# A change to a kernel

A Trainium2 kernel in Tile for eight cores. Each change is traced through the code before it is run; then its result is given, and at the end why.

## The inputs

From the reference program:

~~~python
D_MODEL = 1024
BATCH = 1
SEQ = 512
DEPTH = 2
N_A_LAYERS = DEPTH // 2
N_B_LAYERS = DEPTH - N_A_LAYERS
SSM_EXPAND = 2
D_INNER = SSM_EXPAND * D_MODEL
SSM_HEAD_DIM = 64
SSM_HEADS = D_INNER // SSM_HEAD_DIM
SSM_GROUPS = 4
SSM_HEADS_PER_GROUP = SSM_HEADS // SSM_GROUPS
SSM_STATE = 128
SSM_CONV = 4
SSM_CHUNK = 128
SSM_CONV_DIM = D_INNER + 2 * SSM_GROUPS * SSM_STATE
SSM_IN_DIM = D_INNER + SSM_CONV_DIM + SSM_HEADS
ATT_HEAD_DIM = 64
ATT_HEADS = D_MODEL // (2 * ATT_HEAD_DIM)
ATT_V_DIM = 2 * ATT_HEAD_DIM
ATT_BLOCK = 128
K_DIM = ATT_HEADS * 2 * ATT_HEAD_DIM
V_TOTAL = ATT_HEADS * ATT_V_DIM
NUM_BUCKETS = 32
MAX_DISTANCE = 128
FFN_DIM = 256 * ((8 * D_MODEL // 3 + 255) // 256)
FFN_CONV = 3
EPS = 1e-6
kernel_name = 'yoco_mamba2_diffattn_convffn'
~~~

The reference program's inputs, by name, type and shape, before any split over the cores:

~~~text
x: bfloat16 [1, 512, 1024]
ssm_ln_g: bfloat16 [1, 1024]
ssm_in_w: bfloat16 [1, 1024, 5152]
ssm_conv_w: bfloat16 [1, 4, 3072]
ssm_conv_b: bfloat16 [1, 3072]
ssm_dt_bias: bfloat16 [1, 32]
ssm_a_log: bfloat16 [1, 32]
ssm_d: bfloat16 [1, 32]
ssm_norm_g: bfloat16 [1, 2048]
ssm_out_w: bfloat16 [1, 2048, 1024]
kv_ln_g: bfloat16 [1024]
kv_w: bfloat16 [1024, 2048]
k_norm_g: bfloat16 [64]
rel_bias: bfloat16 [32, 8]
attn_ln_g: bfloat16 [1, 1024]
q_w: bfloat16 [1, 1024, 1024]
q_norm_g: bfloat16 [1, 64]
lam_vecs: bfloat16 [1, 4, 64]
subln_g: bfloat16 [1, 128]
attn_out_w: bfloat16 [1, 1024, 1024]
ffn_ln_g: bfloat16 [2, 1024]
ffn_up_w: bfloat16 [2, 1024, 5632]
ffn_conv_w: bfloat16 [2, 3, 5632]
ffn_conv_b: bfloat16 [2, 5632]
ffn_down_w: bfloat16 [2, 2816, 1024]
~~~

## The kernel

This version passes the check below.

~~~python
import math
import numpy as np
import concourse.bass as bass
import concourse.tile as tile
from concourse import mybir
BF = mybir.dt.bfloat16
H = mybir.dt.float16
F32 = mybir.dt.float32
I32 = mybir.dt.int32
A = mybir.ActivationFunctionType
M = mybir.AluOpType
X = mybir.AxisListType.X
C8 = ("core_a", "core_b", "hbm")
GROUPS = [list(range(8))]
EPS = 1e-6
LAM_INIT = 0.8 - 0.6 * math.exp(-0.3)
MAGIC = float(0x5F3759DF)
NEG = -30000.0
NCH = 2
TC = 512 // NCH
TS = TC // 8
NB = TC // 128
FT = [(0, 128), (128, 128), (256, 96)]
def input_shard_spec():
    return {
        "ssm_out_w": (None, C8, None),
        "ssm_norm_g": (None, C8),
        "ssm_dt_bias": (None, C8),
        "ssm_a_log": (None, C8),
        "ssm_d": (None, C8),
        "rel_bias": (None, C8),
        "q_w": (None, None, C8),
        "attn_out_w": (None, C8, None),
        "ffn_down_w": (None, C8, None),
    }
def _bucket(dist):
    n = np.maximum(dist, 0)
    nf = np.maximum(n, 1).astype(np.float32)
    large = 16 + (np.log(nf / np.float32(16)) / np.float32(math.log(8.0)) * np.float32(16)).astype(np.int32)
    return np.where(n < 16, n, np.minimum(large, 31))
def _constants():
    i = np.arange(128)
    ident = np.eye(128, dtype=np.float16)
    triu = (i[:, None] <= i[None, :]).astype(np.float16)
    maskgt = (i[:, None] > i[None, :]).astype(np.float16)
    ones = np.ones((128, 128), np.float16)
    blk = (i[:, None] // 64 == i[None, :] // 64).astype(np.float16)
    c16 = np.concatenate([ident, triu, maskgt, ones, blk], axis=1)
    m = np.arange(384)
    dist = 255 - m
    oh = np.zeros((32, 384), np.float16)
    oh[_bucket(dist), m] += 1
    oh[31, :] -= 1
    oh[:, dist < 0] = 0
    rowmask = np.where(dist < 0, NEG, 0.0).astype(np.float16)
    pad = np.zeros((128, 768), np.float16)
    pad[:32, :384] = oh
    pad[:, 384:] = rowmask[None]
    return np.concatenate([c16, pad], axis=1)
def kernel(tc: tile.TileContext, ins: dict, outs: list) -> None:
    nc = tc.nc
    V, S, P, T = nc.vector, nc.scalar, nc.gpsimd, nc.tensor
    E = mybir.EngineType
    out = outs[0]
    pid = nc.sync.partition_id()
    cdram = nc.inline_tensor(_constants(), name="kconst")
    with tc.sbuf_pool(name="wt", bufs=1) as wp, tc.sbuf_pool(name="wk", bufs=2) as kp, tc.psum_pool(
        name="ps", bufs=1
    ) as pp, tc.tile_pool(name="dr", bufs=1, space=bass.MemoryType.DRAM) as dp, tc.manual_schedule(
        engines={E.PE, E.DVE, E.Activation, E.SP}
    ):
        def mm(name):
            return pp.tile([128, 512], F32, name=name, tag="mm", bufs=4)
        def sx(name, shape=(128, 512), dtype=F32):
            return pp.tile(list(shape), dtype, name=name, tag="sx", bufs=4)
        def bc(ap, shape):
            return ap.to_broadcast(shape)
        def wload(dst, src):
            nc.sync.dma_start(out=dst, in_=src.rearrange("(k p) c -> p k c", p=128))
        xt = wp.tile([NCH * TS, 1024], BF, name="xt")
        nc.sync.dma_start(
            out=xt[:], in_=ins["x"][0].rearrange("(c r t) d -> r c t d", c=NCH, r=8)[bass.ds(pid, 1)].rearrange(
                "o c t d -> (o c) t d"
            )
        )
        kc = wp.tile([128, 1408], H, name="kc")
        nc.scalar.dma_start(out=kc[:, 0:640], in_=cdram[:, 0:640])
        ident, triu, maskgt, ones, blk = (kc[:, j * 128:(j + 1) * 128] for j in range(5))
        onehot, rowmask = kc[0:32, 640:1024], kc[:, 1024:1408]
        g0t = wp.tile([8, 128], BF, name="g0t")
        nc.scalar.dma_start(out=g0t[:], in_=ins["ssm_ln_g"][0].rearrange("(k p) -> k p", p=128))
        win = wp.tile([128, 8, 772], BF, name="win")
        gpo = (pid // 2) * 128
        ssm_in = ins["ssm_in_w"][0]
        pr = wp.tile([128, 704], BF, name="pr")
        V.memset(pr[:], 0.0)
        epst = wp.tile([128, 1], F32, name="epst")
        V.memset(epst[:], EPS)
        cw, cb = ins["ssm_conv_w"][0], ins["ssm_conv_b"]
        bv = wp.tile([128, 12], BF, name="bv")
        for j, nm in enumerate(("ssm_dt_bias", "ssm_a_log", "ssm_d")):
            P.dma_start(out=bv[:, 4 * j:4 * j + 4], in_=ins[nm][0:1, :].to_broadcast([128, 4]))
        gt = wp.tile([37, 128], BF, name="gt")
        def grow(r0, n, src):
            P.dma_start(out=gt[r0:r0 + n, :], in_=src)
        grow(0, 16, ins["ffn_ln_g"].rearrange("l (k p) -> (l k) p", p=128))
        grow(32, 2, ins["ssm_norm_g"][0].rearrange("(k p) -> k p", p=128))
        grow(16, 8, ins["kv_ln_g"][:].rearrange("(k p) -> k p", p=128))
        grow(24, 8, ins["attn_ln_g"][0].rearrange("(k p) -> k p", p=128))
        grow(34, 1, ins["subln_g"][:, :])
        for h in range(2):
            P.dma_start(out=gt[35:36, 64 * h:64 * h + 64], in_=ins["q_norm_g"][0:1, :])
            P.dma_start(out=gt[36:37, 64 * h:64 * h + 64], in_=ins["k_norm_g"][:].unsqueeze(0))
        wload(win[:, :, 768:772], ssm_in[:, bass.ds(pid * 4 + 5120, 4)])
        wload(win[:, :, 512:640], ssm_in[:, bass.ds(gpo + 4096, 128)])
        for q, n, src in ((0, 4, cw), (4, 1, cb)):
            nc.sync.dma_start(
                out=pr[q:q + n, 352:608].rearrange("k (h c) -> k h c", h=2),
                in_=src[:, 2048:3072].rearrange("k (h c) -> k h c", h=2)[:, :, bass.ds(gpo, 128)],
            )
            nc.sync.dma_start(out=pr[q:q + n, 0:256], in_=src[:, bass.ds(pid * 256, 256)])
        wload(win[:, :, 640:768], ssm_in[:, bass.ds(gpo + 4608, 128)])
        wload(win[:, :, 256:512], ssm_in[:, bass.ds(pid * 256 + 2048, 256)])
        gate_n = [0]
        def gate(ap):
            gate_n[0] += 1
            t = wp.tile([1, 16], H, name=f"gate{gate_n[0]}")
            nc.sync.dma_start(out=t[:], in_=ap)
        wup, wdn = [None, None], [None, None]
        def load_ffn(l):
            u = wp.tile([128, 8, 704], BF, name=f"wup{l}")
            for h in range(2):
                wload(u[:, :, 352 * h:352 * h + 352], ins["ffn_up_w"][l][:, bass.ds(pid * 352 + 2816 * h, 352)])
            d = wp.tile([128, 3, 1024], BF, name=f"wdn{l}")
            dw = ins["ffn_down_w"][l]
            nc.sync.dma_start(out=d[:, 0:2, :], in_=dw[0:256, :].rearrange("(k p) c -> p k c", p=128))
            nc.sync.dma_start(out=d[0:96, 2, :], in_=dw[256:352, :])
            wup[l] = u
            wdn[l] = d
        wout = wp.tile([128, 2, 1024], BF, name="wout")
        wqkvh = wp.tile([128, 8, 384], H, name="wqkvh")
        wouth = wp.tile([128, 2, 1024], H, name="wouth")
        wo = wp.tile([128, 1024], BF, name="wo")
        lv = wp.tile([128, 4, 64], BF, name="lv")
        rb = wp.tile([32, 1], BF, name="rb")
        idb = wp.tile([128, 128], BF, name="idb")
        V.tensor_copy(idb[:], ident)
        S.preload_act_table_set("natural_log_exp_and_others")
        spare = []
        def fill(n=1):
            for _ in range(min(n, len(spare))):
                spare.pop(0)()
        pend = []
        def flush():
            while pend:
                pend.pop(0)()
        def table(name):
            S.preload_act_table_set(name)
        LNEXP, SILU = "natural_log_exp_and_others", "silu_and_others"
        def rsqrt(v, shape, name):
            y = kp.tile(shape, F32, name=name + "y")
            a = kp.tile(shape, F32, name=name + "a")
            V.tensor_scalar(y[:].bitcast(I32), v.bitcast(I32), -0.5, MAGIC, M.mult, M.add)
            for _ in range(2):
                V.tensor_tensor(a[:], y[:], y[:], M.mult)
                V.scalar_tensor_tensor(a[:], a[:], -0.5, v, M.mult, M.mult)
                V.scalar_tensor_tensor(y[:], a[:], 1.5, y[:], M.add, M.mult)
                flush()
            return y
        def rsqrt_act(v, shape, name, dtype=F32, **kw):
            y = kp.tile(shape, F32, name=name + "l", bufs=1)
            S.activation(y[:], v, A.Ln, **kw)
            z = kp.tile(shape, dtype, name=name + "e", bufs=1)
            S.activation(z[:], y[:], A.Exp, scale=-0.5)
            return z
        g0p = sx("g0p", (128, 8), BF)
        T.transpose(g0p[:], g0t[:], idb[0:8, 0:8])
        g0 = wp.tile([128, 8], F32, name="g0")
        V.tensor_copy(g0[:], g0p[:])
        xp = sx("xp", (128, 8, NCH * TS), BF)
        for k in range(8):
            T.transpose(xp[:, k, :], xt[:, k * 128:(k + 1) * 128], idb[0:NCH * TS, 0:NCH * TS])
        xres = [wp.tile([128, 8, TS], F32, name=f"xres{c}") for c in range(NCH)]
        xalls = [None] * NCH
        xgs = [None] * NCH
        sqs = [None] * NCH
        def norm1(c, gain):
            xr = xres[c]
            sq = kp.tile([128, 8, TS], BF, name="sq")
            S.activation(sq[:], xr[:], A.Square)
            xg = xr
            if gain is not None:
                xg = kp.tile([128, 8, TS], F32, name="xg")
                P.tensor_tensor(xg[:], xr[:], bc(gain.unsqueeze(2), [128, 8, TS]), M.mult)
            sqs[c], xgs[c] = sq, xg
        def norm2(c, act=False):
            sq, xg = sqs[c], xgs[c]
            ss = sx("ss")
            for k in range(8):
                T.matmul(ss[:, :TS], ones, sq[:, k, :], start=k == 0, stop=k == 7)
            if act:
                r = rsqrt_act(ss[:, :TS], [128, TS], "nr", bias=epst[:], scale=1.0 / 1024)
            else:
                v = kp.tile([128, TS], F32, name="nv")
                V.tensor_scalar(v[:], ss[:, :TS], 1.0 / 1024, EPS, M.mult, M.add)
                r = rsqrt(v[:], [128, TS], "nr")
            xh = kp.tile([128, 8, TS], H, name="xh")
            V.tensor_tensor(xh[:], xg[:], bc(r[:].unsqueeze(1), [128, 8, TS]), M.mult)
            xall = kp.tile([128, 8, 8, TS], H, name="xall")
            with tc.collective(replica_groups=GROUPS, shared_outs=[xall[:]], sems=1, stream=c) as cc:
                inc = cc.remote_dma_broadcast_einops(
                    xall[:].rearrange("p r k t -> p r (k t)"),
                    xh[:].rearrange("p k t -> p (k t)"),
                    remote_sem=cc.sems[0],
                    repeat="R p f -> S p R f",
                )
                cc.wait_inc(cc.sems[0], inc, acquire=[xall[:]])
            xalls[c] = xall
        recs = [None] * NCH
        def exchange(c, snd, width, dtype):
            rec = kp.tile([128, 8, width], dtype, name="rec", tag="rec")
            with tc.collective(replica_groups=GROUPS, shared_outs=[rec[:]], sems=1, stream=c) as cc:
                inc = cc.remote_dma_broadcast_einops(
                    rec[:], snd[:], remote_sem=cc.sems[0], rearrange="R p S f -> S p R f"
                )
                cc.wait_inc(cc.sems[0], inc, acquire=[rec[:]])
            recs[c] = rec
        def project(snd, lhs, rhs):
            n = len(rhs)
            def part(ps, dd, ks):
                for j in range(2):
                    for k in ks:
                        T.matmul(ps[:, j * TC:(j + 1) * TC], lhs(k, 2 * dd + j), rhs[k], start=k == 0, stop=k == n - 1)
            def put(eng, ps, dd, j0, j1):
                o = snd[:, :, (2 * dd + j0) * TS:(2 * dd + j1) * TS].rearrange("p s (j t) -> p j s t", t=TS)
                i = ps[:, j0 * TC:j1 * TC].rearrange("p (j s t) -> p j s t", s=8, t=TS)
                if eng is S:
                    S.copy(o, i)
                else:
                    V.tensor_copy(o, i)
            for dd in range(3):
                ps = mm("pj")
                part(ps, dd, range(n))
                put(S, ps, dd, 0, 2)
            for j, eng in ((0, V), (1, S)):
                ps = mm("pj")
                for k in range(n):
                    T.matmul(ps[:, j * TC:(j + 1) * TC], lhs(k, 6 + j), rhs[k], start=k == 0, stop=k == n - 1)
                put(eng, ps, 3, j, j + 1)
        def reduce_add(c, rec):
            sm = sx("sm")
            for r in range(8):
                T.matmul(sm[:, :TC], ident, rec[:, r, 0:TC], start=r == 0, stop=r == 7)
            xr = xres[c][:].rearrange("p k t -> p (k t)")
            V.tensor_tensor(xr, xr, sm[:, :TC], M.add)
        def warm(n):
            ps = sx("warm")
            for _ in range(n):
                T.matmul(ps[:], ident, kc[:, 0:512], start=True, stop=True)
        for c in range(NCH):
            V.tensor_copy(xres[c][:], xp[:, :, c * TS:(c + 1) * TS])
            norm1(c, g0[:])
            norm2(c, act=True)
            warm(4 if c == 0 else 2)
        par = wp.tile([128, 6, 48], F32, name="par")
        pcols = [(0, 128), (128, 128), (256, 96), (352, 128), (480, 128), (608, 96)]
        pssm = [0, 1, 3, 4]
        def params(b, r0, r1):
            o, n = pcols[b]
            tp = sx("tp", (128, 48), BF)
            T.transpose(tp[0:n, 0:r1], pr[0:r1, o:o + n], idb[0:r1, 0:r1])
            V.tensor_copy(par[0:n, b, r0:r1], tp[0:n, r0:r1])
        dsm = wp.tile([128, 18, 128], H, name="dsm")
        bvf = wp.tile([128, 12], F32, name="bvf")
        aneg = wp.tile([128, 4], F32, name="aneg")
        dch = wp.tile([128, 2], F32, name="dch")
        def sdiag(i):
            for k in range(4):
                V.tensor_scalar(dsm[:, 4 * i + k, :], ident, par[:, pssm[i], k:k + 1], None, M.mult)
        def dskip():
            for i in range(2):
                V.tensor_scalar(dsm[:, 16 + i, :], ident, dch[:, i:i + 1], None, M.mult)
        for i in (2, 3, 0, 1):
            params(pssm[i], 0, 5)
        sdiag(2)
        V.tensor_copy(bvf[:], bv[:])
        S.activation(aneg[:], bvf[:, 4:8], A.Exp)
        for j in range(2):
            dv = bvf[64 * j:64 * j + 64, 8:12].rearrange("p (t j) -> p t j", j=2)[:, :, j]
            V.tensor_copy(dch[64 * j:64 * j + 64, :], dv)
        idf = wp.tile([4, 4], F32, name="idf")
        V.tensor_copy(idf[:], ident[0:4, 0:4])
        g = wp.tile([128, 37], F32, name="g")
        dff = wp.tile([128, 36, 128], H, name="dff")
        def gains():
            gp = sx("gp", (128, 38), BF)
            T.transpose(gp[:, 0:37], gt[:], idb[0:37, 0:37])
            V.tensor_copy(g[:], gp[:, 0:37])
        def fold_out():
            for k in range(2):
                V.tensor_scalar(wouth[:, k, :], wout[:, k, :], g[:, 32 + k:33 + k], None, M.mult)
        def fdiag(l, b, k):
            o, n = pcols[b]
            return lambda: V.tensor_scalar(
                dff[0:n, 18 * l + 3 * b + k, 0:n],
                ident[0:n, 0:n],
                par[0:n, b, 32 + 3 * l + k:33 + 3 * l + k],
                None,
                M.mult,
            )
        gate(xalls[0][0:1, 7, 7, 0:16])
        wload(win[:, :, 0:256], ssm_in[:, bass.ds(pid * 256, 256)])
        nc.sync.dma_start(out=wout[:], in_=ins["ssm_out_w"][0].rearrange("(k p) c -> p k c", p=128))
        load_ffn(0)
        for q, n, src in (
            (32, 6, ins["ffn_conv_w"].rearrange("l k c -> (l k) c")),
            (38, 2, ins["ffn_conv_b"]),
        ):
            nc.sync.dma_start(
                out=pr[q:q + n, :].rearrange("k (h c) -> k h c", h=2),
                in_=src.rearrange("k (h c) -> k h c", h=2)[:, :, bass.ds(pid * 352, 352)],
            )
        sue = wp.tile([128, 4, 3 + 512], H, name="sue")
        V.memset(sue[:, :, 0:3], 0.0)
        sxb = wp.tile([128, 4, 512], H, name="sxb")
        dt = wp.tile([128, 4, 4], F32, name="dt")
        a16 = wp.tile([128, 4, 4], H, name="a16")
        st32 = wp.tile([128, 4, 64], F32, name="st32")
        st16 = wp.tile([128, 4, 64], H, name="st16")
        dec = wp.tile([128, 4, 4, 128], H, name="dec")
        ebc = wp.tile([128, 4, 4, 128], H, name="ebc")
        wde = wp.tile([128, 4, 4], F32, name="wde")
        dtw = [None] * NCH
        def steps(c):
            dq = sx("dq")
            for k in range(8):
                T.matmul(dq[0:4, :TC], win[:, k, 768:772], xalls[c][:, :, k, :], start=k == 0, stop=k == 7)
            dqs = kp.tile([4, TC], F32, name="dqs")
            V.tensor_copy(dqs[:], dq[0:4, :TC])
            dtw[c] = dqs
        def steps2(c):
            dqs = dtw[c]
            w = sx("dtw")
            bl = slice(c * NB, c * NB + NB)
            for b in range(NB):
                T.transpose(w[:, 4 * b:4 * b + 4], dqs[:, b * 128:b * 128 + 128], idf[:])
            shp = [128, NB, 4]
            d = kp.tile(shp, F32, name="dtr")
            V.tensor_tensor(
                d[:],
                w[:, 0:4 * NB].rearrange("p (n h) -> p n h", h=4),
                bc(bvf[:, 0:4].unsqueeze(1), shp),
                M.add,
            )
            na = kp.tile(shp, F32, name="dna")
            V.scalar_tensor_tensor(na[:], d[:], -1.0, d[:], M.mult, M.min)
            S.activation(na[:], na[:], A.Exp)
            S.activation(na[:], na[:], A.Ln, bias=1.0)
            V.scalar_tensor_tensor(dt[:, bl, :], d[:], 0.0, na[:], M.max, M.add)
            V.scalar_tensor_tensor(a16[:, bl, :], dt[:, bl, :], -1.0, bc(aneg[:].unsqueeze(1), shp), M.mult, M.mult)
            dtw[c] = w
        ams = [None] * 4
        def decay0(n):
            am = kp.tile([128, 4, 128], H, name="am")
            V.tensor_tensor(
                am[:],
                bc(maskgt.unsqueeze(1), [128, 4, 128]),
                bc(a16[:, n, :].unsqueeze(2), [128, 4, 128]),
                M.mult,
            )
            ams[n] = am
        def decay(n):
            am = ams[n]
            eb = sx("eb")
            for h in range(4):
                T.matmul(eb[:, h * 128:h * 128 + 128], bc(a16[:, n, h:h + 1], [128, 128]), triu, start=True, stop=True)
            S.activation(ebc[:, n].rearrange("p h l -> p (h l)"), eb[:], A.Exp)
            sg = sx("sg")
            for h in range(4):
                T.matmul(sg[:, h * 128:h * 128 + 128], am[:, h, :], triu, start=True, stop=True)
            S.activation(dec[:, n].rearrange("p h l -> p (h l)"), sg[:], A.Exp)
            w, b = dtw[n // NB], n % NB
            T.matmul(w[:, 16 + 4 * b:20 + 4 * b], maskgt, a16[:, n, :], start=True, stop=True)
        def decay2(c):
            bl = slice(c * NB, c * NB + NB)
            wv = wde[:, bl, :].rearrange("p n h -> p (n h)")
            S.activation(wv, dtw[c][:, 16:16 + 4 * NB], A.Exp)
            V.tensor_tensor(wde[:, bl, :], wde[:, bl, :], dt[:, bl, :], M.mult)
        def mamba(c):
            xall = xalls[c]
            t0 = c * TC
            def inproj(c0):
                ps = mm("ip")
                for k in range(8):
                    T.matmul(ps[:, :TC], win[:, k, c0:c0 + 128], xall[:, :, k, :], start=k == 0, stop=k == 7)
                return ps
            def pre(i):
                ps = inproj(256 + 128 * i)
                S.copy(sue[:, i, 3 + t0:3 + t0 + TC], ps[:, :TC])
            def conv(i):
                cv = mm("cv")
                for k in range(4):
                    T.matmul(cv[:, :TC], dsm[:, 4 * i + k, :], sue[:, i, t0 + k:t0 + k + TC], start=k == 0, stop=k == 3)
                S.activation(sxb[:, i, t0:t0 + TC], cv[:, :TC], A.Silu, bias=par[:, pssm[i], 4:5])
            gz = kp.tile([128, 2, TC], H, name="gz")
            if c == 0:
                steps(0)
                sdiag(3)
                pre(2)
                steps2(0)
                steps(1)
                decay0(0)
                decay0(1)
                pre(3)
                decay(0)
                steps2(1)
                pre(0)
                decay(1)
                decay0(2)
                decay0(3)
                sdiag(0)
                decay2(0)
                pre(1)
                decay(2)
                sdiag(1)
                dskip()
                decay(3)
                decay2(1)
                z0 = inproj(0)
                z1 = inproj(128)
                table(SILU)
                gains()
                fold_out()
            else:
                pre(2)
                pre(3)
                table(LNEXP)
                yield
                pre(0)
                pre(1)
                yield
                table(SILU)
                z0 = inproj(0)
                z1 = inproj(128)
            conv(2)
            conv(3)
            for i, ps in enumerate((z0, z1)):
                S.activation(gz[:, i, :], ps[:, :TC], A.Silu)
            yield
            mts = []
            for b in range(NB):
                n = c * NB + b
                tl = slice(n * 128, n * 128 + 128)
                cb_ = sx("cb")
                T.matmul(cb_[:, 0:128], sxb[:, 2, tl], sxb[:, 3, tl], start=True, stop=True)
                cbm = kp.tile([128, 128], H, name="cbm")
                V.tensor_tensor(cbm[:], cb_[:, 0:128], triu, M.mult)
                mt = kp.tile([128, 4, 128], H, name="mt")
                V.tensor_tensor(mt[:], dec[:, n], bc(cbm[:].unsqueeze(1), [128, 4, 128]), M.mult)
                mts.append(mt)
            conv(0)
            conv(1)
            if c == 0:
                for b in range(6):
                    params(b, 32, 40)
            yield
            y2 = kp.tile([128, 2, TC], H, name="y2")
            xs = []
            for b in range(NB):
                n = c * NB + b
                tl = slice(n * 128, n * 128 + 128)
                xtk = sx("xtk", (128, 3, 128), H)
                for j in (2, 0, 1):
                    T.transpose(xtk[:, j, :], sxb[:, j, tl], ident)
                xts = kp.tile([128, 3, 128], H, name="xts")
                S.copy(xts[:], xtk[:])
                xv = xts[:, 0:2, :].rearrange("p j (q d) -> p (j q) d", d=64)
                xw = cx = None
                bt = xts[:, 2, :]
                if n < 3:
                    xw = kp.tile([128, 4, 64], H, name="xw")
                    V.tensor_tensor(xw[:], xv, bc(wde[:, n, :].unsqueeze(2), [128, 4, 64]), M.mult)
                xdt = kp.tile([128, 4, 64], H, name="xdt")
                V.tensor_tensor(xdt[:], xv, bc(dt[:, n, :].unsqueeze(2), [128, 4, 64]), M.mult)
                if n > 0:
                    cx = kp.tile([128, 4, 128], H, name="cx")
                    V.tensor_tensor(cx[:], ebc[:, n], bc(sxb[:, 3, tl].unsqueeze(1), [128, 4, 128]), M.mult)
                xs.append((xw, bt, xdt, cx))
            yield
            def update(n, sv):
                if n == 0:
                    S.copy(st16[:], sv)
                    V.tensor_copy(st32[:], sv)
                else:
                    V.tensor_tensor(st32[:], st32[:], bc(ebc[:, n, :, 127:128], [128, 4, 64]), M.mult)
                    V.tensor_tensor(st32[:], st32[:], sv, M.add)
                    V.tensor_copy(st16[:], st32[:])
            for b in range(NB):
                n = c * NB + b
                tl = slice(n * 128, n * 128 + 128)
                xw, bt, xdt, cx = xs[b]
                sv = None
                if n < 3:
                    sps = sx("sps")
                    T.matmul(sps[:, 0:256], bt, xw[:].rearrange("p h d -> p (h d)"), start=True, stop=True)
                    sv = sps[:, 0:256].rearrange("p (h d) -> p h d", h=4)
                yps = mm("yps")
                for h in range(4):
                    yo = yps[64 * (h % 2):64 * (h % 2) + 64, (h // 2) * 128:(h // 2) * 128 + 128]
                    T.matmul(yo, dsm[:, 16 + h // 2, 64 * (h % 2):64 * (h % 2) + 64], sxb[:, h // 2, tl], start=True, stop=False)
                    T.matmul(yo, xdt[:, h, :], mts[b][:, h, :], start=False, stop=n == 0)
                    if n > 0:
                        T.matmul(yo, st16[:, h, :], cx[:, h, :], start=False, stop=True)
                if n in (0, 2):
                    update(n, sv)
                def gated():
                    V.tensor_tensor(
                        y2[:, :, b * 128:b * 128 + 128],
                        yps[:, 0:256].rearrange("p (i l) -> p i l", i=2),
                        gz[:, :, b * 128:b * 128 + 128],
                        M.mult,
                    )
                if n == 3:
                    pend.append(gated)
                else:
                    gated()
                if n == 1:
                    update(n, sv)
                yield
            flush()
            ysq = kp.tile([128, 2, TC], BF, name="ysq")
            S.activation(ysq[:], y2[:], A.Square)
            W = TC + 2 * TS
            sndi = kp.tile([128, 8, W // 2], I32, name="sndm", tag="snd")
            snd = sndi[:].bitcast(H)
            project(snd, lambda k, d: wouth[:, k, d * 128:d * 128 + 128], [y2[:, 0, :], y2[:, 1, :]])
            ssy = sx("ssy")
            for i in range(2):
                T.matmul(ssy[:, :TC], ones, ysq[:, i, :], start=i == 0, stop=i == 1)
            V.tensor_copy(sndi[:, :, TC // 2:W // 2].bitcast(F32), ssy[:, :TC].rearrange("p (s t) -> p s t", s=8))
            exchange(c, sndi, W // 2, I32)
        g16s = [None] * NCH
        def group_scale(c):
            W = TC + 2 * TS
            reci = recs[c]
            rec = reci[:].bitcast(H)
            rs = reci[:, :, TC // 2:W // 2].bitcast(F32).rearrange("p (g j) t -> p g j t", j=2)
            gv = kp.tile([128, 4, TS], F32, name="gv")
            V.tensor_tensor(gv[:], rs[:, :, 0, :], rs[:, :, 1, :], M.add)
            g16 = rsqrt_act(gv[:], [128, 4, TS], "gr", H, bias=epst[:], scale=1.0 / 512)
            rs2 = kp.tile([128, 8, TC], H, name="rs2", tag="rs2", bufs=1)
            for r in range(8):
                V.tensor_tensor(
                    rs2[:, r, :].rearrange("p (k t) -> p k t", k=8),
                    rec[:, r, 0:TC].rearrange("p (k t) -> p k t", k=8),
                    bc(g16[:, r // 2, :].unsqueeze(1), [128, 8, TS]),
                    M.mult,
                )
            recs[c] = rs2
        fue = [None, None]
        def ffn(l, c):
            xall = xalls[c]
            t0 = c * TC
            pbi = 38 + l
            if c == 0:
                fue[l] = wp.tile([128, 6, 2 + 512], H, name=f"fue{l}", tag="fue")
                V.memset(fue[l][:, :, 0:2], 0.0)
            ue = fue[l]
            hid = kp.tile([128, 3, TC], H, name="hid")
            def up(m):
                o, n = FT[m]
                ps = mm("up")
                for j in range(2):
                    for k in range(8):
                        T.matmul(
                            ps[0:n, j * TC:(j + 1) * TC],
                            wup[l][:, k, 352 * j + o:352 * j + o + n],
                            xall[:, :, k, :],
                            start=k == 0,
                            stop=k == 7,
                        )
                uv = ue[0:n, :, 2 + t0:2 + t0 + TC].rearrange("p (j m) t -> p j m t", j=2)[:, :, m, :]
                S.copy(uv, ps[0:n, :].rearrange("p (j t) -> p j t", j=2))
            def conv(m):
                o, n = FT[m]
                cv = mm("fcv")
                for j in range(2):
                    b = m + 3 * j
                    for k in range(3):
                        T.matmul(
                            cv[0:n, j * TC:(j + 1) * TC],
                            dff[0:n, 18 * l + 3 * b + k, 0:n],
                            ue[0:n, b, t0 + k:t0 + k + TC],
                            start=k == 0,
                            stop=k == 2,
                        )
                sg = kp.tile([128, TC], H, name="fsg", bufs=3)
                S.activation(sg[0:n, :], cv[0:n, 0:TC], A.Silu, bias=par[0:n, m, pbi:pbi + 1])
                def gating():
                    V.scalar_tensor_tensor(
                        hid[0:n, m, :], cv[0:n, TC:2 * TC], par[0:n, m + 3, pbi:pbi + 1], sg[0:n, :], M.add, M.mult
                    )
                if m == 2:
                    pend.append(gating)
                else:
                    gating()
            if l == 0 and c == 0:
                table(LNEXP)
            up(0)
            yield
            up(1)
            yield
            if c == 0:
                table(SILU)
            conv(0)
            yield
            up(2)
            yield
            conv(1)
            yield
            conv(2)
            yield
            flush()
            snd = kp.tile([128, 8, TC], H, name="sndf", tag="snd")
            project(
                snd,
                lambda k, d: wdn[l][0:FT[k][1], k, d * 128:d * 128 + 128],
                [hid[0:n, m, :] for m, (o, n) in enumerate(FT)],
            )
            exchange(c, snd, TC, H)
        kT = wp.tile([128, 512], H, name="kT")
        vt = wp.tile([128, 4, 128], H, name="vt")
        lam = wp.tile([128, 1], F32, name="lam")
        sgl = wp.tile([128, 1], F32, name="sgl")
        qkgc = wp.tile([128, 1], F32, name="qkgc")
        dbias = wp.tile([128, 256], H, name="dbias")
        lams = wp.tile([128, 2], F32, name="lams")
        wqkv = wp.tile([128, 8, 384], BF, name="wqkv")
        def load_attention():
            wload(wqkv[:, :, 0:128], ins["q_w"][0])
            wload(wqkv[:, :, 128:256], ins["kv_w"][:, bass.ds(pid * 128, 128)])
            wload(wqkv[:, :, 256:384], ins["kv_w"][:, bass.ds(pid * 128 + 1024, 128)])
            nc.sync.dma_start(out=kc[:, 640:1408], in_=cdram[:, 640:1408])
            nc.sync.dma_start(
                out=lv[:].rearrange("p a b -> p (a b)"),
                in_=ins["lam_vecs"][0].rearrange("a b -> (a b)").unsqueeze(0).to_broadcast([128, 256]),
            )
            nc.sync.dma_start(out=rb[:], in_=ins["rel_bias"][:, :])
            nc.sync.dma_start(out=wo[:], in_=ins["attn_out_w"][0])
        def bias_tile():
            rbp = sx("rbp")
            T.matmul(rbp[:, :384], bc(rb[:], [32, 128]), onehot, start=True, stop=True)
            rrow = wp.tile([128, 384], H, name="rrow")
            V.tensor_tensor(rrow[:], rbp[:, :384], rowmask, M.add)
            rdr = dp.tile([128 * 384], H, name="rdr")
            nc.sync.dma_start(out=rdr[:].rearrange("(p f) -> p f", p=128), in_=rrow[:])
            nc.sync.dma_start(
                out=dbias[:], in_=rdr[127:127 + 128 * 383].rearrange("(q w) -> q w", w=383)[:, 0:256]
            )
            V.tensor_scalar(sgl[:], g[:, 34:35], 1.0 - LAM_INIT, None, M.mult)
            V.scalar_tensor_tensor(qkgc[:], g[:, 35:36], 0.125, g[:, 36:37], M.mult, M.mult)
            lamt = wp.tile([128, 2, 64], F32, name="lamt")
            lv2 = lv[:].rearrange("p (a b) d -> p a b d", b=2)
            V.tensor_tensor(lamt[:], lv2[:, :, 0, :], lv2[:, :, 1, :], M.mult)
            V.tensor_reduce(lams[:], lamt[:], X, M.add)
        def fold_qkv(k, a, b, gi):
            return lambda: V.tensor_scalar(wqkvh[:, k, a:b], wqkv[:, k, a:b], g[:, gi + k:gi + k + 1], None, M.mult)
        def attention(c):
            xall = xalls[c]
            def chan(dst, o):
                for k in range(8):
                    T.matmul(dst, wqkvh[:, k, o:o + 128], xall[:, :, k, :], start=k == 0, stop=k == 7)
            if c == 0:
                table(LNEXP)
            ps = mm("qk")
            chan(ps[:, 0:TC], 0)
            chan(ps[:, TC:2 * TC], 128)
            sq = kp.tile([128, 2 * TC], BF, name="qsq")
            S.activation(sq[:], ps[:], A.Square)
            if c == 0:
                lame = wp.tile([128, 2], F32, name="lame")
                S.activation(lame[:], lams[:], A.Exp)
                V.tensor_tensor(lam[:], lame[:, 1:2], lame[:, 0:1], M.subtract)
                V.tensor_scalar(lam[:], lam[:], -LAM_INIT, None, M.add)
            pv = mm("pv")
            chan(pv[:, 0:TC], 256)
            yield
            ssq = sx("ssq")
            T.matmul(ssq[:], blk, sq[:], start=True, stop=True)
            r = rsqrt_act(ssq[:], [128, 2 * TC], "qr", bias=epst[:], scale=1.0 / 64)
            vv = kp.tile([128, TC], H, name="vv")
            V.tensor_copy(vv[:], pv[:, 0:TC])
            vp = sx("vp", (128, 2, 128), H)
            for b in range(NB):
                T.transpose(vp[:, b, :], vv[:, b * 128:b * 128 + 128], ident)
            S.copy(vt[:, c * NB:c * NB + NB, :], vp[:])
            V.tensor_tensor(kT[:, c * TC:(c + 1) * TC], ps[:, TC:2 * TC], r[:, TC:2 * TC], M.mult)
            qT = kp.tile([128, TC], H, name="qT")
            V.scalar_tensor_tensor(qT[:], ps[:, 0:TC], qkgc[:], r[:, 0:TC], M.mult, M.mult)
            yield
            es, ds = [], []
            for b in range(NB):
                n = c * NB + b
                w = (n + 1) * 128
                for j in range(2):
                    lg = mm("lg")
                    h = slice(64 * j, 64 * j + 64)
                    T.matmul(lg[:, 0:w], qT[h, b * 128:b * 128 + 128], kT[h, 0:w], start=True, stop=False)
                    bw = min(w, 256)
                    T.matmul(lg[:, w - bw:w], ident, dbias[:, 256 - bw:256], start=False, stop=True)
                    mx = kp.tile([128, 1], F32, name="mx", bufs=4)
                    V.tensor_reduce(mx[:], lg[:, 0:w], X, M.max, negate=True)
                    e = kp.tile([128, 512], H, name="e", bufs=4)
                    s = kp.tile([128, 1], F32, name="s", bufs=4)
                    S.activation(e[:, 0:w], lg[:, 0:w], A.Exp, bias=mx[:], accum_out=s[:])
                    es.append(e)
                    ds.append(s)
            yield
            op = sx("op")
            for b in range(NB):
                n = c * NB + b
                dg = kp.tile([128, 2, 128], H, name="dg")
                for j in range(2):
                    s = ds[2 * b + j]
                    V.reciprocal(s[:], s[:])
                    if j == 0:
                        V.tensor_scalar(dg[:, j, :], ident, s[:], None, M.mult)
                    else:
                        V.tensor_scalar(dg[:, j, :], ident, s[:], lam[:], M.mult, M.mult)
                pt = sx("pt")
                for k in range(n + 1):
                    for j in range(2):
                        T.matmul(
                            pt[:, k * 128:k * 128 + 128],
                            es[2 * b + j][:, k * 128:k * 128 + 128],
                            dg[:, j, :],
                            start=j == 0,
                            stop=j == 1,
                        )
                pts = kp.tile([128, 512], H, name="pts")
                w = (n + 1) * 128
                if b == 0:
                    S.copy(pts[:, 0:w], pt[:, 0:w])
                else:
                    h = w // 2
                    S.copy(pts[:, 0:h], pt[:, 0:h])
                    V.tensor_copy(pts[:, h:w], pt[:, h:w])
                yield
                for k in range(n + 1):
                    T.matmul(
                        op[:, b * 128:b * 128 + 128], vt[:, k, :], pts[:, k * 128:k * 128 + 128], start=k == 0, stop=k == n
                    )
            osq = kp.tile([128, TC], BF, name="osq")
            S.activation(osq[:], op[:, 0:TC], A.Square)
            yield
            oss = sx("oss")
            T.matmul(oss[:, 0:TC], ones, osq[:], start=True, stop=True)
            ro = rsqrt_act(oss[:, 0:TC], [128, TC], "ro", bias=epst[:], scale=1.0 / 128)
            oT = kp.tile([128, TC], H, name="oT")
            V.scalar_tensor_tensor(oT[:], op[:, 0:TC], sgl[:], ro[:], M.mult, M.mult)
            yield
            snd = kp.tile([128, 8, TC], H, name="snda", tag="snd")
            project(snd, lambda k, d: wo[:, d * 128:d * 128 + 128], [oT[:]])
            exchange(c, snd, TC, H)
        def final(c):
            rec = recs[c]
            sm = sx("sm")
            for r in range(8):
                T.matmul(sm[:, :TC], ident, rec[:, r, 0:TC], start=r == 0, stop=r == 7)
            xb = kp.tile([128, 8 * TS], BF, name="xb")
            V.tensor_tensor(xb[:], xres[c][:].rearrange("p k t -> p (k t)"), sm[:, :TC], M.add)
            xpt = sx("xpt", (128, 2, 128), BF)
            for k in range(8):
                q = k // 2
                T.transpose(xpt[TS * q:TS * q + TS, k % 2, :], xb[:, k * TS:(k + 1) * TS], idb[:])
            fo = kp.tile([128, 256], BF, name="fo")
            V.tensor_copy(fo[:], xpt[:].rearrange("p k d -> p (k d)"))
            fin = kp.tile([128, 8, 256], BF, name="fin", tag="xall")
            with tc.collective(replica_groups=GROUPS, shared_outs=[fin[:]], sems=1, stream=c) as cc:
                inc = cc.remote_dma_broadcast_einops(fin[:], fo[:], remote_sem=cc.sems[0], repeat="R p f -> S p R f")
                cc.wait_inc(cc.sems[0], inc, acquire=[fin[:]])
            for q in range(4):
                (nc.sync, nc.scalar)[q % 2 if c else 0].dma_start(
                    out=out[0, c * TC:(c + 1) * TC, q * 256:(q + 1) * 256].rearrange("(r t) f -> t r f", t=TS),
                    in_=fin[TS * q:TS * q + TS, :, :],
                )
        def run(stage, *hooks):
            i = 0
            for i, _ in enumerate(stage):
                for at, call in hooks:
                    if at == i:
                        call()
        def resid(c, gain):
            def go():
                reduce_add(c, recs[c])
                norm1(c, gain)
            return go
        def after(c, act=False):
            return lambda: norm2(c, act)
        def seq(*calls):
            def go():
                for f in calls:
                    f()
            return go
        g1, g3 = g[:, 0:8], g[:, 8:16]
        load_attention()
        spare += [fdiag(0, b, k) for b in (0, 3, 1, 4, 2, 5) for k in range(3)]
        run(mamba(0), (4, lambda: fill(6)))
        gate(recs[0].bitcast(H)[0:1, 7, 0:16])
        load_ffn(1)
        run(
            mamba(1),
            (0, lambda: fill(len(spare))),
            (1, lambda: group_scale(0)),
            (3, resid(0, g1)),
            (6, after(0)),
        )
        spare += [fold_qkv(k, a, b, gi) for k in range(8) for a, b, gi in ((0, 128, 24), (128, 384, 16))]
        run(
            ffn(0, 0),
            (0, lambda: fill(4)),
            (1, lambda: group_scale(1)),
            (2, resid(1, g1)),
            (3, after(1)),
        )
        bias_tile()
        att = [None] * NCH
        def begin(c):
            att[c] = attention(c)
            next(att[c])
        run(
            ffn(0, 1),
            (0, resid(0, None)),
            (1, after(0)),
            (2, lambda: fill(len(spare))),
            (5, lambda: begin(0)),
        )
        spare += [fdiag(1, b, k) for b in (0, 3, 1, 4, 2, 5) for k in range(3)]
        run(att[0], (0, lambda: fill(6)), (1, resid(1, None)), (2, after(1, True)), (4, lambda: fill(4)))
        f1 = ffn(1, 0)
        run(
            attention(1),
            (0, lambda: fill(4)),
            (1, resid(0, g3)),
            (2, after(0, True)),
            (3, lambda: fill(len(spare))),
            (4, lambda: next(f1)),
            (5, lambda: next(f1)),
        )
        run(f1, (1, resid(1, g3)), (2, after(1)))
        run(ffn(1, 1), (4, lambda: final(0)))
        final(1)
~~~

## The check

Each version is built for the chip and then run in the instruction-level simulator with its race detector on. The run must end, and the outputs must be finite and agree with the reference within bounds. A version can fail by a data race, a semaphore race, a deadlock, NaN or inf, wrong values, a read of memory that it has not written, or a refusal by the build. The simulator fills memory that was never written with NaN and refuses most reads of bytes that still belong to an earlier tile. Tile gives a tile its slot at its first write; tiles of one tag take their slots in the order in which the code first writes them, while other ready work may be reordered; a deadlock over slots is found when the kernel is built.

## Change 1, to the kernel above

~~~diff
--- before.py
+++ after.py
@@ -101,16 +101,11 @@
         for j, nm in enumerate(("ssm_dt_bias", "ssm_a_log", "ssm_d")):
             P.dma_start(out=bv[:, 4 * j:4 * j + 4], in_=ins[nm][0:1, :].to_broadcast([128, 4]))
         gt = wp.tile([37, 128], BF, name="gt")
-        def grow(r0, n, src):
-            P.dma_start(out=gt[r0:r0 + n, :], in_=src)
+        V.memset(gt[:], 0.0)
+        def grow(r0, n, src, eng=P):
+            eng.dma_start(out=gt[r0:r0 + n, :], in_=src)
+        grow(32, 2, ins["ssm_norm_g"][0].rearrange("(k p) -> k p", p=128))
         grow(0, 16, ins["ffn_ln_g"].rearrange("l (k p) -> (l k) p", p=128))
-        grow(32, 2, ins["ssm_norm_g"][0].rearrange("(k p) -> k p", p=128))
-        grow(16, 8, ins["kv_ln_g"][:].rearrange("(k p) -> k p", p=128))
-        grow(24, 8, ins["attn_ln_g"][0].rearrange("(k p) -> k p", p=128))
-        grow(34, 1, ins["subln_g"][:, :])
-        for h in range(2):
-            P.dma_start(out=gt[35:36, 64 * h:64 * h + 64], in_=ins["q_norm_g"][0:1, :])
-            P.dma_start(out=gt[36:37, 64 * h:64 * h + 64], in_=ins["k_norm_g"][:].unsqueeze(0))
         wload(win[:, :, 768:772], ssm_in[:, bass.ds(pid * 4 + 5120, 4)])
         wload(win[:, :, 512:640], ssm_in[:, bass.ds(gpo + 4096, 128)])
         for q, n, src in ((0, 4, cw), (4, 1, cb)):
@@ -151,9 +146,10 @@
             for _ in range(min(n, len(spare))):
                 spare.pop(0)()
         pend = []
-        def flush():
-            while pend:
+        def flush(n=99):
+            while pend and n > 0:
                 pend.pop(0)()
+                n -= 1
         def table(name):
             S.preload_act_table_set(name)
         LNEXP, SILU = "natural_log_exp_and_others", "silu_and_others"
@@ -165,7 +161,7 @@
                 V.tensor_tensor(a[:], y[:], y[:], M.mult)
                 V.scalar_tensor_tensor(a[:], a[:], -0.5, v, M.mult, M.mult)
                 V.scalar_tensor_tensor(y[:], a[:], 1.5, y[:], M.add, M.mult)
-                flush()
+                flush(1)
             return y
         def rsqrt_act(v, shape, name, dtype=F32, **kw):
             y = kp.tile(shape, F32, name=name + "l", bufs=1)
@@ -184,20 +180,26 @@
         xalls = [None] * NCH
         xgs = [None] * NCH
         sqs = [None] * NCH
-        def norm1(c, gain):
+        sss = [None] * NCH
+        def norm1(c, gain, eng=P):
             xr = xres[c]
             sq = kp.tile([128, 8, TS], BF, name="sq")
             S.activation(sq[:], xr[:], A.Square)
             xg = xr
             if gain is not None:
                 xg = kp.tile([128, 8, TS], F32, name="xg")
-                P.tensor_tensor(xg[:], xr[:], bc(gain.unsqueeze(2), [128, 8, TS]), M.mult)
+                eng.tensor_tensor(xg[:], xr[:], bc(gain.unsqueeze(2), [128, 8, TS]), M.mult)
             sqs[c], xgs[c] = sq, xg
         def norm2(c, act=False):
-            sq, xg = sqs[c], xgs[c]
+            sq = sqs[c]
             ss = sx("ss")
             for k in range(8):
                 T.matmul(ss[:, :TS], ones, sq[:, k, :], start=k == 0, stop=k == 7)
+            sss[c] = ss
+            if act:
+                norm3(c, True)
+        def norm3(c, act=False):
+            ss, xg = sss[c], xgs[c]
             if act:
                 r = rsqrt_act(ss[:, :TS], [128, TS], "nr", bias=epst[:], scale=1.0 / 1024)
             else:
@@ -225,7 +227,7 @@
                 )
                 cc.wait_inc(cc.sems[0], inc, acquire=[rec[:]])
             recs[c] = rec
-        def project(snd, lhs, rhs):
+        def project(snd, lhs, rhs, mid=None):
             n = len(rhs)
             def part(ps, dd, ks):
                 for j in range(2):
@@ -242,6 +244,8 @@
                 ps = mm("pj")
                 part(ps, dd, range(n))
                 put(S, ps, dd, 0, 2)
+            if mid:
+                mid()
             for j, eng in ((0, V), (1, S)):
                 ps = mm("pj")
                 for k in range(n):
@@ -259,7 +263,7 @@
                 T.matmul(ps[:], ident, kc[:, 0:512], start=True, stop=True)
         for c in range(NCH):
             V.tensor_copy(xres[c][:], xp[:, :, c * TS:(c + 1) * TS])
-            norm1(c, g0[:])
+            norm1(c, g0[:], V)
             norm2(c, act=True)
             warm(4 if c == 0 else 2)
         par = wp.tile([128, 6, 48], F32, name="par")
@@ -292,10 +296,10 @@
         V.tensor_copy(idf[:], ident[0:4, 0:4])
         g = wp.tile([128, 37], F32, name="g")
         dff = wp.tile([128, 36, 128], H, name="dff")
-        def gains():
+        def gains(a, b):
             gp = sx("gp", (128, 38), BF)
             T.transpose(gp[:, 0:37], gt[:], idb[0:37, 0:37])
-            V.tensor_copy(g[:], gp[:, 0:37])
+            V.tensor_copy(g[:, a:b], gp[:, a:b])
         def fold_out():
             for k in range(2):
                 V.tensor_scalar(wouth[:, k, :], wout[:, k, :], g[:, 32 + k:33 + k], None, M.mult)
@@ -429,7 +433,8 @@
                 z0 = inproj(0)
                 z1 = inproj(128)
                 table(SILU)
-                gains()
+                gains(0, 16)
+                gains(32, 34)
                 fold_out()
             else:
                 pre(2)
@@ -442,11 +447,14 @@
                 table(SILU)
                 z0 = inproj(0)
                 z1 = inproj(128)
+            yield
             conv(2)
             conv(3)
             for i, ps in enumerate((z0, z1)):
                 S.activation(gz[:, i, :], ps[:, :TC], A.Silu)
             yield
+            conv(0)
+            conv(1)
             mts = []
             for b in range(NB):
                 n = c * NB + b
@@ -454,16 +462,17 @@
                 cb_ = sx("cb")
                 T.matmul(cb_[:, 0:128], sxb[:, 2, tl], sxb[:, 3, tl], start=True, stop=True)
                 cbm = kp.tile([128, 128], H, name="cbm")
-                V.tensor_tensor(cbm[:], cb_[:, 0:128], triu, M.mult)
                 mt = kp.tile([128, 4, 128], H, name="mt")
-                V.tensor_tensor(mt[:], dec[:, n], bc(cbm[:].unsqueeze(1), [128, 4, 128]), M.mult)
                 mts.append(mt)
-            conv(0)
-            conv(1)
+                def masked(n=n, cb_=cb_, cbm=cbm, mt=mt):
+                    V.tensor_tensor(cbm[:], cb_[:, 0:128], triu, M.mult)
+                    V.tensor_tensor(mt[:], dec[:, n], bc(cbm[:].unsqueeze(1), [128, 4, 128]), M.mult)
+                pend.append(masked)
             if c == 0:
                 for b in range(6):
                     params(b, 32, 40)
             yield
+            flush()
             y2 = kp.tile([128, 2, TC], H, name="y2")
             xs = []
             for b in range(NB):
@@ -533,11 +542,12 @@
             W = TC + 2 * TS
             sndi = kp.tile([128, 8, W // 2], I32, name="sndm", tag="snd")
             snd = sndi[:].bitcast(H)
-            project(snd, lambda k, d: wouth[:, k, d * 128:d * 128 + 128], [y2[:, 0, :], y2[:, 1, :]])
-            ssy = sx("ssy")
-            for i in range(2):
-                T.matmul(ssy[:, :TC], ones, ysq[:, i, :], start=i == 0, stop=i == 1)
-            V.tensor_copy(sndi[:, :, TC // 2:W // 2].bitcast(F32), ssy[:, :TC].rearrange("p (s t) -> p s t", s=8))
+            def squares():
+                ssy = sx("ssy")
+                for i in range(2):
+                    T.matmul(ssy[:, :TC], ones, ysq[:, i, :], start=i == 0, stop=i == 1)
+                V.tensor_copy(sndi[:, :, TC // 2:W // 2].bitcast(F32), ssy[:, :TC].rearrange("p (s t) -> p s t", s=8))
+            project(snd, lambda k, d: wouth[:, k, d * 128:d * 128 + 128], [y2[:, 0, :], y2[:, 1, :]], squares)
             exchange(c, sndi, W // 2, I32)
         g16s = [None] * NCH
         def group_scale(c):
@@ -637,6 +647,12 @@
         lams = wp.tile([128, 2], F32, name="lams")
         wqkv = wp.tile([128, 8, 384], BF, name="wqkv")
         def load_attention():
+            grow(16, 8, ins["kv_ln_g"][:].rearrange("(k p) -> k p", p=128), nc.sync)
+            grow(24, 8, ins["attn_ln_g"][0].rearrange("(k p) -> k p", p=128), nc.sync)
+            grow(34, 1, ins["subln_g"][:, :], nc.sync)
+            for h in range(2):
+                nc.sync.dma_start(out=gt[35:36, 64 * h:64 * h + 64], in_=ins["q_norm_g"][0:1, :])
+                nc.sync.dma_start(out=gt[36:37, 64 * h:64 * h + 64], in_=ins["k_norm_g"][:].unsqueeze(0))
             wload(wqkv[:, :, 0:128], ins["q_w"][0])
             wload(wqkv[:, :, 128:256], ins["kv_w"][:, bass.ds(pid * 128, 128)])
             wload(wqkv[:, :, 256:384], ins["kv_w"][:, bass.ds(pid * 128 + 1024, 128)])
@@ -795,8 +811,10 @@
                 reduce_add(c, recs[c])
                 norm1(c, gain)
             return go
-        def after(c, act=False):
+        def sums(c, act=False):
             return lambda: norm2(c, act)
+        def after(c):
+            return lambda: norm3(c)
         def seq(*calls):
             def go():
                 for f in calls:
@@ -812,16 +830,19 @@
             mamba(1),
             (0, lambda: fill(len(spare))),
             (1, lambda: group_scale(0)),
-            (3, resid(0, g1)),
-            (6, after(0)),
+            (2, resid(0, g1)),
+            (3, sums(0)),
+            (4, after(0)),
         )
+        gains(16, 32)
+        gains(34, 37)
         spare += [fold_qkv(k, a, b, gi) for k in range(8) for a, b, gi in ((0, 128, 24), (128, 384, 16))]
         run(
             ffn(0, 0),
             (0, lambda: fill(4)),
             (1, lambda: group_scale(1)),
-            (2, resid(1, g1)),
-            (3, after(1)),
+            (3, resid(1, g1)),
+            (4, seq(sums(1), after(1))),
         )
         bias_tile()
         att = [None] * NCH
@@ -831,22 +852,22 @@
         run(
             ffn(0, 1),
             (0, resid(0, None)),
-            (1, after(0)),
+            (1, seq(sums(0), after(0))),
             (2, lambda: fill(len(spare))),
             (5, lambda: begin(0)),
         )
         spare += [fdiag(1, b, k) for b in (0, 3, 1, 4, 2, 5) for k in range(3)]
-        run(att[0], (0, lambda: fill(6)), (1, resid(1, None)), (2, after(1, True)), (4, lambda: fill(4)))
+        run(att[0], (0, lambda: fill(6)), (1, resid(1, None)), (2, sums(1, True)), (4, lambda: fill(4)))
         f1 = ffn(1, 0)
         run(
             attention(1),
             (0, lambda: fill(4)),
             (1, resid(0, g3)),
-            (2, after(0, True)),
+            (2, sums(0, True)),
             (3, lambda: fill(len(spare))),
             (4, lambda: next(f1)),
             (5, lambda: next(f1)),
         )
-        run(f1, (1, resid(1, g3)), (2, after(1)))
+        run(f1, (1, resid(1, g3)), (2, seq(sums(1), after(1))))
         run(ffn(1, 1), (4, lambda: final(0)))
         final(1)
~~~

### Trace

**Step 1. The hunks.**
- `gt` gains a `V.memset`. `grow` takes an engine, and only rows 0–15 and 32–33 stay on the Pool queue.
- `flush(n=99)` pops at most n closures, and `rsqrt` calls `flush(1)` twice.
- `norm1` takes an engine. `norm2` splits into sums and `norm3`, with the PSUM tile kept in `sss`.
- `project` gets `mid`. The start-up `norm1` runs on V.
- `gains(a, b)` copies only some columns of `g`.
- `mamba` gains a yield before `conv(2)`, `conv(0)` and `conv(1)` move before the cb matmuls, and the DVE masks become closures in `pend`.
- `squares` moves inside `project`.
- `load_attention` loads the other `gt` rows through `nc.sync`.
- Hook numbers change, `after` splits, and two late `gains` calls are added.

**Step 2. Is every row of `gt` written before it is transposed?** `gains(0, 16)` transposes all 37 rows: `T.transpose(gp[:, 0:37], gt[:], idb[0:37, 0:37])`. The memset covers rows 0–36 from partition 0, and the DMAs overwrite 0–15 and 32–33. `load_attention()` is called before `run(mamba(0), ...)`, so its writes to rows 16–31, 34, 35 and 36 also precede the first transpose in traced order. Dependencies follow that order, so the transpose waits for those DMAs too.

Can that wait close a cycle? The SP queue ahead holds `gate(xalls[0]...)`, which needs only the first broadcast, then weight loads into fresh tiles. `gate(recs[0]...)`, which needs mamba(0), comes after the `gt` loads. No cycle. All rows hold real gains by the first transpose.

**Step 3. Are the columns of `g` written before use?** `fold_out` reads 32 and 33, copied by `gains(32, 34)` on the line above it. `g1` and `g3` are columns 0–15, from `gains(0, 16)`. `fold_qkv` reads 16–31 and `bias_tile` reads 34–36; both are called after `gains(16, 32)` and `gains(34, 37)`. The PSUM reads are bf16 at 2-byte multiples, which is legal. The copied ranges cover 0–36 exactly.

**Step 4. Slots of `sx` in mamba(0).** Four slots. The first writes are cb_0 and cb_1, whose readers are now deferred, then six `tp` tiles from `params(b, 32, 40)`, and only then `flush()` with the masks. DVE order is therefore six `tp` copies, masked 0, masked 1.

Would tp2 need cb_0's slot? Under strict rotation, cb_0, cb_1, tp0 and tp1 fill the four slots, and tp2 would wait for masked 0, which stands behind tp2's own copy on DVE: a cycle. Tile, however, takes a slot from a pool of free ones, so tp0's slot returns after its copy and serves tp2.

The unchanged lines show the same distinction. `w` of `steps2(0)` is followed by dq, eb, sg and then the second `w`, while the first `w` is still written by `decay(1)` and read by `decay2(0)` afterwards. Strict rotation would lock there, yet that version builds. Two slots stay held and two circulate through tp0–tp5; the last `tp` copy is followed by the masks, which free both. No deadlock.

**Step 5. Slots of `sx` in mamba(1).** Yields: 0 after `pre(3)`, 1 after `pre(1)`, 2 after z0 and z1, 3 after gz, 4 after the cb matmuls, 5 after xs, 6 and 7 in the final loop.
- Hook 1 writes `rs2`.
- Hook 2 writes `sm`, which the DVE add consumes.
- Hook 3 writes `ss` and holds it.
- cb_0 and cb_1 then follow, so three slots are held at most.
- Hook 4 runs `norm3(0)`: `nv` reads `ss`, the first `flush(1)` emits masked 0 and the second masked 1.

No new `sx` tile is needed before those. The cb matmuls wait on Silu of conv 2 and 3, which wait only on earlier work. The `flush()` after yield 4 finds an empty list.

**Step 6. Closures.** `masked` binds n, cb_, cbm and mt as defaults, so the loop does not change them. `mts` holds tiles whose first write comes at the flush, before the yps matmuls read `mts[b]`. `cbm` and `mt` have two buffers and two live tiles per pass. mamba(0)'s `mt` readers are on PE before mamba(1)'s masks.

`gated` for n == 3 still captures b and yps late, but b == 1 is the last trip and `flush()` follows at once. `gating` for m == 2 is appended before yield 5 of `ffn`; every `norm3` with `rsqrt` in an ffn runs at hook 4 or earlier, so no such call meets it. `begin(0)` at hook 5 calls no `rsqrt`.

**Step 7. Banks of `mm`.** z0, z1, cv(2) and cv(3) fill the four slots. The ACT reads of all four are emitted before `conv(0)`, so `conv(0)` and `conv(1)` find slots released by instructions earlier on ACT. The hooks at 2 and 3 use only `sx`. `norm1`'s Square sits on ACT before the Silus and depends on `sm`, hence on `rs2` and the DVE, with nothing later. No loop.

**Step 8. `norm3` order and buffers.** `sums(0)` at hook 3 follows `norm1` at hook 2, which sets `sqs` and `xgs`; `after(0)` at 4 reads `sss[0]` set at 3. The new `xall` for chunk 0 needs the old chunk-0 tile free. Its readers lie in mamba(0), `steps(0)` and the early gate, all traced earlier; mamba(1) holds `xalls[1]`. In ffn(0,0), hook 3 then hook 4 gives resid, sums, `norm3`. The new xall for chunk 1 is ready in traced order before `ffn(0, 1)` starts. `rs2` has one buffer: `group_scale(1)` comes in ffn(0,0), after `resid(0, g1)` has read it.

Collective order per stream is unchanged: the stream-0 broadcast still precedes `exchange(1)` and the next stream-0 exchange. How the collective guards peers' slots is not in the printed lines, but the reuse pattern is the same with an earlier emission point.

**Step 9. Activation tables.** `group_scale(0)` at hook 1 falls before `table(SILU)`; `group_scale(1)` at ffn hook 1 falls before `table(SILU)` as well. The moved norms use the DVE path. The `sums(c, True)` calls sit in attention under LNEXP and run `norm3` themselves. No Ln or Exp falls under SILU.

**Step 10. `squares`.** It runs after three `pj` pieces. `ysq` and `sndi` are already defined, and `ssy` is a single `sx` tile. The DVE copy writes words TC//2 to W//2, disjoint from the projected halves, and all precede `exchange`. Values are the same.

**Step 11. `norm1` on V at start-up.** Both inputs are SBUF tiles starting at partition 0, fp32, with `g0` written by V earlier; the dependency is tracked. Legal, and no quadrant mismatch. The fdiag fill at mamba(0) hook 4 now falls one block earlier, still after `params(b, 32, 40)`.

**Step 12. Weighing.** No fault stands. The riskiest access is the cb_ tiles held over six `tp` tiles in mamba(0). It is closed by free-slot allocation, since `V.tensor_copy(par[0:n, b, r0:r1], tp[0:n, r0:r1])` frees each `tp` without waiting on a mask. The forecast is that the version passes.

Verdict before the run: it passes the check (chance of passing: 88 in 100).

### Result

The version passed the check.

## Why change 1 passed

A near version read memory that it had not written, or went out of bounds:

~~~text
concourse.bass_interp.WorkerFailure: Worker process crashed during simulation: 1 (exit code 1), 2 (exit code 1), 3 (exit code 1), 4 (exit code 1), 5 (exit code 1), 6 (exit code 1), 7 (exit code 1), 8 (exit code 1)
Worker 1 raised RuntimeError: Attempt to read data for sbuf tensor g_247 (id: 42) accessed memory that's uninitialized
(The other workers' errors are in this exception's `raised`, and on stderr.)
~~~

From that version to this one:

~~~diff
--- before.py
+++ after.py
@@ -665,6 +665,4 @@
             nc.sync.dma_start(out=wo[:], in_=ins["attn_out_w"][0])
         def bias_tile():
-            gains(16, 32)
-            gains(34, 37)
             rbp = sx("rbp")
             T.matmul(rbp[:, :384], bc(rb[:], [32, 128]), onehot, start=True, stop=True)
@@ -837,4 +835,6 @@
             (4, after(0)),
         )
+        gains(16, 32)
+        gains(34, 37)
         spare += [fold_qkv(k, a, b, gi) for k in range(8) for a, b, gi in ((0, 128, 24), (128, 384, 16))]
         run(
~~~

The order of the late `gains` calls could most easily have broken it. `g` is filled in parts: `gains(0, 16)` and `gains(32, 34)` in mamba(0), then `gains(16, 32)` and `gains(34, 37)` after `run(mamba(1), ...)`. The next line puts `fold_qkv` closures in `spare`, and `ffn(0, 0)` runs `(0, lambda: fill(4))`. The first closure, k = 0 with gi = 24, reads `g[:, gi + k:gi + k + 1]`, column 24; the second reads column 16.

The near version made those two calls inside `bias_tile()`, which is called only after `run(ffn(0, 0), ...)`. Four folds were thus traced before any writer of columns 16 to 31, and a dependency can only point to a writer already traced. The message names `g_247` as uninitialized; it does not name the reader, but in the printed code these folds are the only reads of `g` traced before their columns are written. Moving the calls ahead of `spare +=` places the writers first.

The rule, from the code and the message, is that a read traced before any write of its bytes through its tile reads memory that the tile has not written. Columns 34 to 36 were safe either way, since `bias_tile` reads them after `gains(34, 37)` in both versions.

The trace in hindsight. The forecast was right. Step 3 decided it: it puts `fold_qkv` on columns 16–31 and finds the calls earlier, though it does not name the `fill(4)` in `ffn(0, 0)` that runs them. Step 12 ranks the held `cb_` tiles as riskiest; the near run instead shows `g` as a place that did break.

Step 2's "fresh tiles" is loose: `win` already had other columns loaded, and `pr` had been memset and its first rows transposed. Those earlier accesses wait on nothing later, so its finding of no cycle stands. Recounted: four column ranges covering 0–36, eight yields in mamba(1), and two `flush(1)` calls that empty both masks.

Step 4 rests on free-slot allocation, and the result settles that doubt for the build. Step 8 admits that how the collective guards peers' slots is not in the printed lines; the simulator met no fault there, while chip behaviour is not run.

To carry over. When one fill of a table is split into partial column copies, list each deferred closure that reads the table and find the hook that runs it. Check that the copy of its columns is traced before that hook, not merely before the next named stage.
